# A change to a kernel

A Trainium2 kernel in Tile. Each change is traced through the code before it is run; then its result is given, and at the end why.

## The inputs

From the reference program:

~~~python
D_MODEL = 1024
BATCH = 1
SEQ = 1024
DEPTH = 2
N_MEM = 256
X_HEADS = 4
X_HEAD_DIM = 128
X_WIDTH = X_HEADS * X_HEAD_DIM
MLA_HEADS = 12
QK_NOPE = 128
QK_ROPE = 64
V_HEAD = 128
Q_LORA = 384
KV_LORA = 256
ROPE_THETA = 10000.0
MIX_WIDTH = MLA_HEADS * V_HEAD
INNER = MIX_WIDTH + X_WIDTH
RWKV_HEAD = 64
RWKV_HEADS = MIX_WIDTH // RWKV_HEAD
DECAY_LORA = 64
ICLR_LORA = 64
GN_EPS = 64e-5
NORM_EPS = 1e-6
Q_BLOCK = 128
N_MIXERS = 2
N_MLA = (DEPTH + 1) // 2
N_RWKV = DEPTH // 2
MLA_IN = Q_LORA + KV_LORA + QK_ROPE + X_WIDTH + INNER
RWKV_SHIFT = 3 * MIX_WIDTH + DECAY_LORA + ICLR_LORA
RWKV_IN = RWKV_SHIFT + X_WIDTH + INNER
kernel_name = 'hybrid_mla_rwkv7_memxattn_gated'
_first_inputs = setup_inputs
_narrow_inputs = setup_inputs
~~~

The reference program's inputs, by name, type and shape:

~~~text
x: float32 [1, 1024, 1024]
mem: float32 [1, 256, 1024]
positions: int32 [1, 1024]
norm_g: float32 [2, 1024]
mem_norm_g: float32 [2, 1024]
w_mem_kv: float32 [2, 1024, 1024]
w_in_mla: float32 [1, 1024, 3264]
mla_q_norm_g: float32 [1, 384]
mla_kv_norm_g: float32 [1, 256]
mla_w_uq: float32 [1, 384, 2304]
mla_w_ukv: float32 [1, 256, 3072]
w_in_rwkv: float32 [1, 1024, 7296]
rwkv_mu: float32 [1, 4736]
rwkv_w0: float32 [1, 1536]
rwkv_w2: float32 [1, 64, 1536]
rwkv_a0: float32 [1, 1536]
rwkv_a2: float32 [1, 64, 1536]
rwkv_k_k: float32 [1, 1536]
rwkv_k_a: float32 [1, 1536]
rwkv_r_k: float32 [1, 1536]
rwkv_gn_w: float32 [1, 1536]
rwkv_gn_b: float32 [1, 1536]
w_out: float32 [2, 2048, 1024]
final_g: float32 [1024]
~~~

## The kernel

This version passes the check below. Parts that the changes do not touch are left out, as marked.

~~~python
from contextlib import ExitStack
import numpy as np
import concourse.bass as bass
from concourse import mybir
F32 = mybir.dt.float32
F32R = mybir.dt.float32r
BF16 = mybir.dt.bfloat16
I32 = mybir.dt.int32
AF = mybir.ActivationFunctionType
ALU = mybir.AluOpType
AX = mybir.AxisListType
PSUM = bass.MemoryType.PSUM
DRAM = bass.MemoryType.DRAM
P = 128
T = 512
S = 1024
D = 1024
NH = 12
C0 = float(np.exp(-0.5))
S0 = (10, 10, 0)
B0 = 12
MH = (12, 13, 14, 15)
EG = 1
AHEAD = 5
OP = 88
PRE = 28
SC, NM = 11, 11
F0 = ((20, 4), (21, 4), (22, 4), (23, 8), (24, 14), (25, 10))
F1 = ((24, 1), (25, 12), (26, 18), (27, 6))
ATT_SCALE = float(192.0 ** -0.5)
MEM_SCALE = float(128.0 ** -0.5)
NEG = -1.0e30
EPS_N, EPS_G = 1e-6, 64e-5
NEWTON = 3
TWO_PI = 6.283185307179586
HALF_PI = 1.5707963267948966
RC1 = 6.28125
RC2 = float(np.float32(round((TWO_PI - RC1) * 2.0**21) / 2.0**21))
RC3 = float(np.float32(TWO_PI - RC1 - RC2))
CCOL, CONES, CI, CB, CAM, CU = 0, 8, 16, 144, 272, 528
NCST = CU + 256
PNG, PMG, PFG, PQG, PKVG, PMU, PW0 = 0, 16, 32, 40, 43, 45, 82
PA0, PKK, PKA, PRK, PGW, PGB = PW0 + 12, PW0 + 24, PW0 + 36, PW0 + 48, PW0 + 60, PW0 + 72
NPRM = PW0 + 84
def interleave(*gens):
    live = [[0, n, g] for g, n in gens]
    while live:
        it = min(live, key=lambda x: (x[0] + 1) / x[1])
        it[0] += 1
        if next(it[2], "end") == "end":
            live.remove(it)
class Build:
    def __init__(self, tc, A, st):
        self.tc, self.nc, self.A = tc, tc.nc, A
        self.n = 0
        pool = lambda name, bufs, **kw: st.enter_context(tc.tile_pool(name=name, bufs=bufs, **kw))
        self.const = pool("const", 1)
        self.wp = pool("w", 4)
        self.w2p = pool("w2", 1)
        self.ws = pool("ws", 4)
        self.smp = pool("sm", 4)
        self.heap = pool("heap", 54)
        self.heap2 = pool("heap2", 12)
        self.mmp = pool("mmp", 2, space=PSUM)
        self.dram = pool("dram", 1, space=DRAM)
        self.ysp = [None, None]
        dt = lambda s: self.dram.tile([P, T], F32, tag=s, name=s)
        self.mkd = [[dt(f"mk{l}{i}") for i in range(2)] for l in range(2)]
        self.mvd = [[dt(f"mv{l}{i}") for i in range(2)] for l in range(2)]
        self.carry = [self.dram.tile([P, P], F32, tag=f"cr{p}", name=f"cr{p}") for p in range(NH)]
        self.setup()
    def name(self, s):
        self.n += 1
        return f"{s}_{self.n}"
    def g(self, shape=(P, T), dt=F32, s="g"):
        return self.heap.tile(list(shape), dt, tag="g", name=self.name(s))
    def e(self, s, dt=F32):
        return self.heap2.tile([P, T], dt, tag="e", name=self.name(s))
    def c(self, shape, dt, s):
        return self.const.tile(list(shape), dt, tag=s, name=s)
    def setup(self):
        nc, A = self.nc, self.A
        self.cst = self.c([P, NCST], F32, "cst")
        self.prm = self.c([P, NPRM], F32, "prm")
        nc.sync.dma_start(self.prm[:], A["prm"])
        nc.sync.dma_start(self.cst[:, :CB], A["cst"][:, :CB])
        self.ident = self.cst[:, CI : CI + P]
        self.ones = self.cst[:, CONES : CONES + 2]
        self.bones = self.cst[:, CB : CB + P]
        self.col = lambda i: self.cst[:, CCOL + i : CCOL + i + 1]
        self.omu = self.c([P, 37], F32, "omu")
        nc.vector.tensor_scalar(self.omu[:], self.prm[:, PMU : PMU + 37], -1.0, 1.0, ALU.mult, ALU.add)
        self.oka = self.c([P, 12], F32, "oka")
        nc.vector.tensor_scalar(self.oka[:], self.prm[:, PKA : PKA + 12], -1.0, 1.0, ALU.mult, ALU.add)
    def pc(self, i):
        return self.prm[:, i : i + 1]
    def split(self, hi, lo, src):
        self.nc.scalar.copy(hi, src)
        self.nc.vector.tensor_sub(lo, src, hi.bitcast(F32))
    def split_scaled(self, src, scale, s):
        hi, lo = self.g(dt=F32R, s=s + "h"), self.g(dt=F32R, s=s + "l")
        self.nc.scalar.activation(hi[:], src, AF.Copy, scale=scale)
        self.nc.vector.scalar_tensor_tensor(lo[:], src, scale, hi[:].bitcast(F32), ALU.mult, ALU.subtract)
        return hi, lo
    def split_g(self, src, s):
        hi, lo = self.g(dt=F32R, s=s + "h"), self.g(dt=F32R, s=s + "l")
        self.split(hi[:], lo[:], src)
        return hi, lo
    def weights(self, src, cols=1024, shared=False):
        nc = self.nc
        res = []
        for c in range(0, cols, T):
            n = min(T, cols - c)
            raw = self.wp.tile([P, T], F32, tag="wr", name=self.name("wr"))
            hi = self.ws.tile([P, T], F32R, tag="wh", name=self.name("wh"))
            lo = self.ws.tile([P, T], F32R, tag="wl", name=self.name("wl"))
            nc.sync.dma_start(raw[:, :n], src[:, c : c + n])
            nc.scalar.copy(hi[:, :n], raw[:, :n])
            sub = nc.vector.tensor_sub if shared and len(res) % 2 else nc.gpsimd.tensor_sub
# ... lines 120 to 122 left out
    def mm3(self, ps, a, b, start, stop):
        mm = self.nc.tensor.matmul
        mm(ps, a[0], b[0], start=start, stop=False)
        mm(ps, a[0], b[1], start=False, stop=False)
        mm(ps, a[1], b[0], start=False, stop=stop)
    def mmt(self):
        return self.mmp.tile([P, T], F32, tag="mm", name=self.name("mm"))
    def gemm(self, ps, w, x, K, cw=128, begin=True, end=True):
        per = T // cw
        for k in range(K):
            hi, lo = w[k // per]
            o = (k % per) * cw
            self.mm3(ps, (hi[:, o : o + cw], lo[:, o : o + cw]), x[k], begin and k == 0, end and k == K - 1)
    def squares(self, acc, x, N=T):
        nc = self.nc
        if acc is None:
            acc = self.g(s="sqa")
            nc.scalar.activation(acc[:, :N], x, AF.Square)
        else:
            sq = self.g(s="sqb")
            nc.scalar.activation(sq[:, :N], x, AF.Square)
            nc.vector.tensor_add(acc[:, :N], acc[:, :N], sq[:, :N])
        return acc
    def rsqrt(self, q, n):
        V = self.nc.vector
        y, x, u = q[:, :n], q[:, 8 : 8 + n], q[:, 16 : 16 + n]
        V.tensor_scalar(y.bitcast(I32), x.bitcast(I32), 1, None, ALU.arith_shift_right)
        V.tensor_scalar(y.bitcast(I32), y.bitcast(I32), -1.0, float(0x5F3759DF), ALU.mult, ALU.add)
        for _ in range(NEWTON):
            V.tensor_mul(u, y, y)
            V.scalar_tensor_tensor(u, u, -0.5, x, ALU.mult, ALU.mult)
            V.scalar_tensor_tensor(y, u, 1.5, y, ALU.add, ALU.mult)
    def rstd_rows(self, acc, width, aux, N=T):
        nc = self.nc
        n = 2 * N // P
        ps = aux()
        for i in range(0, n, 2):
            nc.tensor.matmul(ps[:, i : i + 2], acc[:, i * 64 : i * 64 + P], self.ones, start=True, stop=True)
        q = self.smp.tile([P, 24], F32, tag="n", bufs=2, name=self.name("n"))
        nc.vector.tensor_scalar(q[:, 8 : 8 + n], ps[:, :n], 1.0 / width, EPS_N, ALU.mult, ALU.add)
        self.rsqrt(q, n)
        w = self.g(s="rw")
        nc.vector.tensor_copy(w[:, :N].rearrange("p (i t) -> p i t", t=P), q[:, 0:n:2].unsqueeze(2).broadcast_to([P, n // 2, P]))
        return w
    def rstd_spread(self, w, aux, N=T, out=None):
        ps = aux()
        for i in range(0, N, P):
            self.nc.tensor.transpose(ps[:, i : i + P], w[:, i : i + P], self.ident)
        r = out or self.g(s="rstd")
        self.nc.scalar.copy(r[:, :N], ps[:, :N])
        return r
    def rstd(self, acc, width, aux, N=T, out=None):
        return self.rstd_spread(self.rstd_rows(acc, width, aux, N), aux, N, out)
    def normed(self, x, gcol, r, N=T):
        t = self.g(s="nrm")
        self.nc.vector.scalar_tensor_tensor(t[:, :N], x, self.pc(gcol), r[:, :N], ALU.mult, ALU.mult)
        return t
    def mem_load(self, aux):
        nc, A = self.nc, self.A
        raw = []
        for i in range(4):
            t = self.g(s="memr")
            nc.sync.dma_start(t[:], A["memT"][:, i * T : (i + 1) * T])
            raw.append(t)
        half = lambda k: raw[k // 2][:, (k % 2) * 256 : (k % 2) * 256 + 256]
        acc = None
        for k in range(8):
            acc = self.squares(acc, half(k), 256)
        return half, self.rstd(acc, D, aux, 256)
# ... lines 192 to 204 left out
    def mem_kv(self, l, ms):
# ... lines 206 to 228 left out
        for i, t in enumerate(mk):
            nc.sync.dma_start(self.mkd[l][i][:].rearrange("p (h m) -> p h m", h=2), t[:])
        for i, t in enumerate(mv):
            nc.sync.dma_start(self.mvd[l][i][:], t[:])
    def softmax(self, segs, out=None):
        nc = self.nc
        sm = self.smp.tile([P, 8], F32, tag="sm", name=self.name("sm"))
# ... lines 236 to 243 left out
        if n > 1:
            nc.vector.tensor_tensor(out=sm[:, 2:3], in0=sm[:, 2:3], in1=sm[:, 3:4], op=ALU.add)
        nc.vector.reciprocal(sm[:, 4:5], sm[:, 2:3])
        for p, (ps, own) in zip(out, segs):
            nc.vector.tensor_scalar_mul(p[:, :own], p[:, :own], sm[:, 4:5])
        return out
    def mem_attn(self, l, h, q, s_tile, pt_tile, o_tile):
        nc = self.nc
        raw = self.g(s="mkr")
        nc.sync.dma_start(raw[:, :256], self.mkd[l][h // 2][:, h % 2 * 256 : h % 2 * 256 + 256])
        src = self.mvd[l][h // 2][:].rearrange("p (b c) -> p b c", b=2)[:, :, h % 2 * P : h % 2 * P + P]
        nc.sync.dma_start(raw[:, 256:].rearrange("p (b c) -> p b c", b=2), src)
        k = self.g(dt=F32R, s="mks")
        self.split(k[:, :256], k[:, 256:], raw[:, :256])
# ... lines 258 to 276 left out
    def out_proj(self, l, hf, xin, fin, ring, tile, groups=((12, 16), (0, 4), (4, 8), (8, 12)), direct=None, held=None, held_tiles=()):
        nc, A = self.nc, self.A
        xs, acc, ys, kept, last = [], None, {}, [], len(groups) - 1
        def load(g):
            raw = []
            for k in range(*groups[g]):
                t = direct(k) if direct else None
                if t is None:
                    t = self.g(s="yr")
                    nc.sync.dma_start(t[:], self.ysp[l][k][hf][:])
                raw.append(t)
            for k, t in zip(range(*groups[g]), raw):
                hi, lo = ring(s="yh", dt=F32R), ring(s="yl", dt=F32R)
                self.split(hi[:], lo[:], t[:])
                ys[k] = (hi[:], lo[:])
        for g, (k0, k1) in enumerate(groups):
# ... lines 293 to 297 left out
            for m in range(8):
                if g == 0:
                    xs.append(self.g(s="xr"))
                    nc.sync.dma_start(xs[m][:], xin(m, hf))
                begin, end, first = True, True, k0
                if hold:
# ... lines 304 to 327 left out
    def norm_split(self, xs, acc, gcol, aux, second=0):
        nc = self.nc
        w = self.rstd_rows(acc, D, aux)
        yield None
        yield None
        r = self.rstd_spread(w, aux)
        for k, x in enumerate(xs):
            nc.vector.scalar_tensor_tensor(x[:], x[:], self.pc(gcol + k), r[:], ALU.mult, ALU.mult)
            hi, lo = ((self.e if k < second else self.g)(s=s, dt=F32R) for s in ("xnh", "xnl"))
            self.split(hi[:], lo[:], x[:])
            yield hi[:], lo[:]
    def layer0(self, ahead):
        nc, A, tc = self.nc, self.A, self.tc
        with ExitStack() as st:
            pool = lambda name, bufs, **kw: st.enter_context(tc.tile_pool(name=name, bufs=bufs, **kw))
# ... lines 343 to 346 left out
            b_tile = lambda: psb.tile([P, T], F32, tag="b", name=self.name("b"))
            t_tile = lambda: pst.tile([P, T], F32, tag="pt", name=self.name("pt"))
            o_tile = lambda: pso.tile([P, T], F32, tag="po", name=self.name("po"))
            tl = lambda shape, dt, s: lp.tile(list(shape), dt, tag=s, name=s)
            xn, rx = [], []
            def load_x(hf):
                raws = [self.g(s="x") for _ in range(8)]
                for k, t in enumerate(raws):
                    nc.sync.dma_start(t[:], A["xT"][k * P : k * P + P, hf * T : hf * T + T])
                yield
                acc, xs = None, []
# ... lines 358 to 371 left out
            def proj(i, hfs=(0, 1)):
                w = self.weights(A["wu0"][i])
                res = []
                for hf in hfs:
                    ps = self.mmt()
                    self.gemm(ps[:], w, xn[hf], 8)
                    t = self.e("u")
                    nc.vector.tensor_mul(t[:], ps[:], rx[hf][:])
                    res.append(t)
                return res
            raw = [[None] * 6 for _ in range(2)]
            def low(hf):
                for i in range(6):
                    w = opening.pop() if opening else self.weights(A["wu0"][i])
                    ps = self.mmt()
                    self.gemm(ps[:], w, xn[hf], 8)
                    t = raw[hf][i] = self.e("c")
                    nc.scalar.copy(t[:], ps[:])
                    nc.vector.tensor_mul(t[:], t[:], rx[hf][:])
                    yield
            def lora(i0, n, gcol, hf, alloc):
                acc = None
                for t in raw[hf][i0 : i0 + n]:
                    acc = self.squares(acc, t[:])
                r = self.rstd(acc, n * P, b_tile)
                res = []
                for i, t in enumerate(raw[hf][i0 : i0 + n]):
                    nc.vector.scalar_tensor_tensor(t[:], t[:], self.pc(gcol + i), r[:], ALU.mult, ALU.mult)
                    hi, lo = (alloc(f"c{x}{i0 + i}{hf}") for x in "hl")
                    self.split(hi[:], lo[:], t[:])
                    res.append((hi[:], lo[:]))
                return res
            cos, sin = tl([P, S], F32, "cos"), tl([P, S], F32, "sin")
            def tables(hf):
                pi = self.heap.tile([P, T], I32, tag="g", name=self.name("pos"))
                nc.sync.dma_start(pi[:], A["pos"][:, hf * T : hf * T + T].broadcast_to([P, T]))
                ang, n = self.g(s="ang"), self.g(s="rn")
                nc.vector.tensor_copy(ang[:], pi[:])
                nc.vector.tensor_scalar_mul(ang[:], ang[:], self.col(0))
                nc.vector.tensor_scalar_mul(n[:], ang[:], 1.0 / TWO_PI)
                ni = self.heap.tile([P, T], I32, tag="g", name=self.name("ni"))
                nc.vector.tensor_copy(ni[:], n[:])
                nc.vector.tensor_copy(n[:], ni[:])
                for rc in (RC1, RC2, RC3):
                    nc.vector.scalar_tensor_tensor(ang[:], n[:], -rc, ang[:], ALU.mult, ALU.add)
                for sg in (1.0, -1.0):
                    nc.vector.tensor_scalar(n[:], ang[:], sg, TWO_PI / 2, ALU.mult, ALU.is_gt)
                    nc.vector.scalar_tensor_tensor(ang[:], n[:], -sg * TWO_PI, ang[:], ALU.mult, ALU.add)
                nc.vector.tensor_scalar(ang[:], ang[:], 3.1415925, -3.1415925, ALU.min, ALU.max)
                sl = slice(hf * T, hf * T + T)
                nc.scalar.activation(sin[:, sl], ang[:], AF.Sin)
                nc.vector.tensor_scalar_mul(sin[:, sl], sin[:, sl], self.col(4))
                nc.vector.scalar_tensor_tensor(n[:], ang[:], -1.0, ang[:], ALU.mult, ALU.max)
                nc.scalar.activation(cos[:, sl], n[:], AF.Sin, bias=self.col(3), scale=-1.0)
            def rope(q, hf):
                sl = slice(hf * T, hf * T + T)
                sw, t = self.g(s="rs"), self.g(s="rt")
                for b in range(4):
                    nc.sync.dma_start(sw[32 * b : 32 * b + 32, :], q[32 * (b ^ 1) : 32 * (b ^ 1) + 32, :])
                nc.vector.tensor_mul(t[:], q[:], cos[:, sl])
                nc.gpsimd.tensor_mul(sw[:], sw[:], sin[:, sl])
                nc.vector.tensor_add(t[:], t[:], sw[:])
                return t
            idb, msk = tl([P, P], BF16, "idb"), tl([P, P], BF16, "msk")
            self.ysp[0] = [[self.dram.tile([P, T], F32, tag=f"y0_{k}_{hf}", name=f"y0_{k}_{hf}") for hf in range(2)] for k in range(16)]
            gsp = [[self.dram.tile([P, T], F32, tag=f"g0_{k}_{hf}", name=f"g0_{k}_{hf}") for hf in range(2)] for k in range(16)]
            cq, ckv, kr = [], [], []
            def lows(hf):
                cq.append(lora(0, 3, PQG, hf, lambda s: tl([P, T], F32R, s)))
                yield
                ckv.append(lora(3, 2, PKVG, hf, lambda s: self.g(dt=F32R, s=s)))
                yield
                kr.append((tl([P, T], F32R, f"krh{hf}"), self.g(dt=F32R, s="krl")))
                self.split(kr[hf][0][:], kr[hf][1][:], rope(raw[hf][5], hf)[:])
                yield
            opening = [self.weights(A["wu0"][0])]
            for _ in load_x(0):
                pass
            later = load_x(1)
            next(later)
            steps = low(0)
            next(steps)
            next(steps)
            nc.sync.dma_start(self.cst[:, CB:], A["cst"][:, CB:])
            nc.vector.tensor_copy(idb[:], self.ident)
            nc.gpsimd.memset(msk[:], 0.0)
# ... lines 458 to 461 left out
            def gate(m):
                res = proj(10 + m)
                for t in res:
                    nc.scalar.activation(t[:], t[:], AF.Silu)
                return res
            def mem_heads():
                for h in range(4):
# ... lines 469 to 472 left out
                    for hf in range(2):
                        q = (qs[hf][0][:], qs[hf][1][:])
                        po = self.mem_attn(0, h, q, b_tile, t_tile, o_tile)
                        y = self.g(s="y")
                        nc.vector.tensor_mul(y[:], po[:], gates[hf][:])
                        nc.sync.dma_start(self.ysp[0][12 + h][hf][:], y[:])
                        yield
            def gates():
                for m in range(12):
                    for hf, t in enumerate(gate(m)):
                        nc.sync.dma_start(gsp[m][hf][:], t[:])
                    yield
            tables(0)
# ... lines 486 to 488 left out
            def memory():
                mem.extend(self.mem_load(b_tile))
                ms.append(self.mem_norm(0, *mem))
                yield
                tables(1)
                yield
# ... lines 495 to 502 left out
            heads = [dict() for _ in range(NH)]
            def project(h):
                hp, hd = h // 2, heads[h]
                rot = []
                if h % 2 == 0:
                    w = self.weights(A["wuq"][12 + hp], 384)
                    hd["qr"], heads[h + 1]["qr"] = [], []
                    for hf in range(2):
                        ps = self.mmt()
                        self.gemm(ps[:], w, cq[hf], 3)
                        q = self.g(s="rq")
                        nc.scalar.activation(q[:], ps[:], AF.Copy, scale=ATT_SCALE)
                        rot.append(rope(q, hf))
                        yield
                hd["qn"], hd["kn"] = [], []
                w = self.weights(A["wuq"][h], 384)
                for hf in range(2):
                    ps = self.mmt()
                    self.gemm(ps[:], w, cq[hf], 3)
                    hd["qn"].append(self.split_scaled(ps[:], ATT_SCALE, "qn"))
                    yield
                w = self.weights(A["wkn"][h], 256)
                for hf in range(2):
                    ps = self.mmt()
                    self.gemm(ps[:], w, ckv[hf], 2)
                    hd["kn"].append(self.split_g(ps[:], "kn"))
                    yield
                for t in rot:
                    a, b = self.g(dt=F32R, s="qsa"), self.g(dt=F32R, s="qsb")
                    nc.scalar.copy(a[0:64, :], t[0:64, :])
                    nc.scalar.copy(b[64:128, :], t[64:128, :])
                    nc.gpsimd.tensor_sub(a[64:128, :], t[0:64, :], a[0:64, :].bitcast(F32))
                    nc.gpsimd.tensor_sub(b[0:64, :], t[64:128, :], b[64:128, :].bitcast(F32))
                    hd["qr"].append(a)
                    heads[h + 1]["qr"].append(b)
                if h % 2 == 0:
                    w = self.weights(A["wv"][hp], 512)[0]
                    hd["v"] = heads[h + 1]["v"] = []
                    for tb in range(4):
                        ps = self.mmt()
                        for j in range(2):
                            t0 = (tb % 2 * 2 + j) * P
                            for k in range(2):
                                c = ckv[tb // 2][k]
                                self.mm3(
                                    ps[:, j * 256 : j * 256 + 256],
                                    (c[0][:, t0 : t0 + P], c[1][:, t0 : t0 + P]),
                                    (w[0][:, k * 256 : k * 256 + 256], w[1][:, k * 256 : k * 256 + 256]),
                                    k == 0,
                                    k == 1,
                                )
                        hd["v"].append(self.split_g(ps[:], "v"))
                        yield
            def scores(h, gq):
                hd = heads[h]
                hf, nk = gq // 2, (gq + 1) * 256
                mm = nc.tensor.matmul
                res = []
                for j in range(2):
                    q0 = gq % 2 * 256 + j * P
                    own = nk - (1 - j) * P
                    qh, ql = (x[:, q0 : q0 + P] for x in hd["qn"][hf])
                    qs = hd["qr"][hf][:, q0 : q0 + P]
                    segs = []
                    for kh in range((nk + T - 1) // T):
                        k0 = kh * T
                        full = min(T, nk - k0)
                        n = min(T, max(own - k0, 256))
                        kn = hd["kn"][kh]
                        ps = b_tile()
                        o = ps[:, :n]
                        mm(o, qh, kn[0][:, :n], start=True, stop=False)
                        mm(o, qh, kn[1][:, :n], start=False, stop=False)
                        mm(o, ql, kn[0][:, :n], start=False, stop=False)
                        mm(o, qs, kr[kh][0][:, :n], start=False, stop=False)
                        last = k0 + full == nk
                        mm(o, qs, kr[kh][1][:, :n], start=False, stop=not last)
                        if last:
                            mm(ps[:, own - k0 - P : own - k0], idb[:], msk[:], start=False, stop=True)
                        segs.append((ps, min(T, own - k0)))
                    res.append(self.softmax(segs, [self.e("p") for _ in segs]))
                return res
            def values(h, gq, pr):
                hd = heads[h]
                nk = (gq + 1) * 256
                if gq % 2 == 0:
                    hd["gt"], hd["y"] = self.g(s="gt"), self.g(s="y")
                    nc.sync.dma_start(hd["gt"][:], gsp[h][gq // 2][:])
                po = o_tile()
                def products(kb2, hl, diag):
                    for i in range(2):
                        kb = kb2 * 2 + i
                        v = hd["v"][kb // 2]
                        o, c = (kb % 2) * 256 + h % 2 * P, (i ^ diag) * 256
                        self.mm3(
                            po[:, :256],
                            (v[0][:, o : o + P], v[1][:, o : o + P]),
                            (hl[0][:, c : c + 256], hl[1][:, c : c + 256]),
                            kb == 0,
                            kb == nk // P - 1,
                        )
                behind = None
                for kb2 in range(nk // 256):
                    pt, diag = t_tile(), int(kb2 == gq)
                    for i in range(2):
                        for j in range(2):
                            o, kb = (i ^ diag) * 256 + j * P, kb2 * 2 + i
                            if diag and o == 0:
                                continue
                            src = pr[j][kb // 4][:, kb % 4 * P : kb % 4 * P + P]
                            nc.tensor.transpose(pt[:, o : o + P], src, self.ident)
                    hl = self.g(dt=F32R, s="pth"), self.g(dt=F32R, s="ptl")
                    if diag:
                        for t in hl:
                            nc.gpsimd.memset(t[:, :P].bitcast(F32), 0.0)
                    z = diag * P
                    self.split(hl[0][:, z:], hl[1][:, z:], pt[:, z:])
                    if behind:
                        products(*behind)
                    behind = kb2, hl, diag
                products(*behind)
                sl = slice(gq % 2 * 256, gq % 2 * 256 + 256)
                nc.vector.tensor_mul(hd["y"][:, sl], po[:, :256], hd["gt"][:, sl])
                if gq % 2 == 1:
                    nc.sync.dma_start(self.ysp[0][h][gq // 2][:], hd["y"][:])
            def attend():
                tasks = [(h, gq) for h in range(NH) for gq in range(4)]
                ahead = 2
                prs = [scores(*t) for t in tasks[:ahead]]
                for i, t in enumerate(tasks):
                    if i + ahead < len(tasks):
                        prs.append(scores(*tasks[i + ahead]))
                    yield
                    values(*t, prs[i])
                    yield
            for _ in project(0):
                pass
            for _ in project(1):
                pass
            att = attend()
            for h in range(NH):
                nxt = project(h + 2) if h + 2 < NH else iter(())
                for i in range(8):
                    if h * 8 + i == OP:
                        ahead()
                    next(att)
                    next(nxt, None)
                for _ in nxt:
                    pass
    def layer1(self, x1, first, second):
        nc, A, tc = self.nc, self.A, self.tc
        with ExitStack() as st:
            pool = lambda name, bufs, **kw: st.enter_context(tc.tile_pool(name=name, bufs=bufs, **kw))
            lp = pool("l1", 1)
            ip = pool("l1i", 1)
            psa = pool("l1a", 2, space=PSUM)
            psb = pool("l1b", 1, space=PSUM)
            psc = pool("l1c", 1, space=PSUM)
            psx = pool("l1x", 1, space=PSUM)
            psy = pool("l1y", 1, space=PSUM)
            a_tile = lambda: psa.tile([P, T], F32, tag="a", name=self.name("a"))
            b_tile = lambda: psb.tile([P, T], F32, tag="b", name=self.name("b"))
            c_tile = lambda: psc.tile([P, T], F32, tag="c", name=self.name("c"))
            y_tile = lambda: psy.tile([P, T], F32, tag="y", name=self.name("y"))
            x_tile = lambda: psx.tile([P, T], F32, tag="x", name=self.name("mm"))
            tl = lambda shape, dt, s: lp.tile(list(shape), dt, tag=s, name=s)
            rmask = tl([P, T], BF16, "rmask")
            nc.gpsimd.memset(rmask[:], 1.0)
            nc.gpsimd.memset(rmask[:].rearrange("p (c t) -> p c t", t=64)[:, :, 0:1], 0.0)
            prev = tl([P, 37], F32, "prev")
            nc.vector.memset(prev[:], 0.0)
            ARs = [tl([P, 8, 256], F32, f"AR{i}") for i in range(3)]
            XTs = [tl([P, 8, 64], F32, f"XT{i}") for i in range(2)]
            U2 = tl([P, 4, P], F32, "U2")
            for t in ARs + XTs + [U2]:
                nc.gpsimd.memset(t[:], 0.0)
            self.ysp[1] = [[self.dram.tile([P, T], F32, tag=f"y1_{k}_{hf}", name=f"y1_{k}_{hf}") for hf in range(2)] for k in range(16)]
            am = self.cst[:, CAM : CAM + 256]
            env = dict(rmask=rmask, am=am, ip=ip, a_tile=a_tile, b_tile=b_tile, c_tile=c_tile, y_tile=y_tile)
            xns, twa = [None, None], [tl([P, T], F32R, f"twa{i}") for i in range(2)]
            items = [dict(AR=ARs[i % 3], XT=XTs[i % 2], U2=U2, p=i % NH, hf=i // NH, twa=twa) for i in range(2 * NH)]
            def proj(i, hf, tile=self.mmt):
                w = self.weights(A["wu1"][i])
                ps = tile()
                self.gemm(ps[:], w, xns[hf], 8)
                return ps
            def shifted(i, hf):
                ps = proj(i, hf)
                t = self.g(s="u")
                nc.scalar.activation(t[:], ps[:], AF.Copy, scale=self.omu[:, i : i + 1])
                mu = self.pc(PMU + i)
                nc.vector.scalar_tensor_tensor(t[:, 1:], ps[:, : T - 1], mu, t[:, 1:], ALU.mult, ALU.add)
                pv = prev[:, i : i + 1]
                nc.vector.scalar_tensor_tensor(t[:, 0:1], pv, mu, t[:, 0:1], ALU.mult, ALU.add)
                if hf == 0:
                    nc.vector.tensor_copy(pv, ps[:, T - 1 :])
                return t
            def begin(hf):
                def load(k):
                    t = self.g(s="x1")
                    nc.sync.dma_start(t[:], x1(k, 1))
                    return t
                xs = first[0][0] if hf == 0 else map(load, range(8))
                xns[hf] = []
                for x in self.norm_split(xs, first[hf][1], PNG + 8, a_tile, 6 * hf):
                    if x:
                        xns[hf].append(x)
                    yield
            def low_rank(hf):
                wa, (tw, ta) = shifted(36, hf), twa
                nc.scalar.activation(wa[0:64, :], wa[0:64, :], AF.Tanh)
                nc.scalar.copy(tw[0:64, :], wa[0:64, :])
                nc.scalar.copy(ta[64:128, :], wa[64:128, :])
                nc.vector.tensor_sub(tw[64:128, :], wa[0:64, :], tw[0:64, :].bitcast(F32))
                nc.vector.tensor_sub(ta[0:64, :], wa[64:128, :], ta[64:128, :].bitcast(F32))
            def gate(m, hf, tile=self.mmt):
                ps = proj(41 + m, hf, tile)
                sg = self.g(s="sg")
                nc.scalar.activation(sg[:], ps[:], AF.Sigmoid)
                nc.vector.tensor_mul(sg[:], ps[:], sg[:])
                return sg
            def gated(m, hf, mix, sg):
                nc.vector.tensor_mul(sg[:], mix, sg[:])
                nc.sync.dma_start(self.ysp[1][m][hf][:], sg[:])
            def project(i):
                d = items[i]
                for j, n in enumerate("rkv"):
                    d[n] = shifted(12 * j + d["p"], d["hf"])
                    yield
            def early_gates(*its):
                for i in its:
                    items[i]["sg"] = gate(items[i]["p"], items[i]["hf"])
                    yield
            def scan(i):
                d = items[i]
                if "sg" not in d:
                    d["sg"] = gate(d["p"], d["hf"])
                    yield
                yield from self.scan(d, env)
                yield
            def norm(i):
                d = items[i]
                yield from self.norm(d, env)
                nc.sync.dma_start(self.ysp[1][d["p"]][d["hf"]][:], d["sg"][:])
                yield
            def mem_head(h, hf):
                ps = proj(37 + h, hf, x_tile)
                q = self.split_scaled(ps[:], MEM_SCALE, "qm")
                yield
                sg = gate(12 + h, hf, x_tile)
                yield
                po = self.mem_attn(1, h, (q[0][:], q[1][:]), a_tile, a_tile, x_tile)
                gated(12 + h, hf, po[:], sg)
            def finish(hf):
                res = [[], None]
                def fin(m, t, acc):
                    res[0].append(t)
                    res[1] = acc
                tile = lambda: (self.mmt if now[0] >= N else x_tile)()
                if hf == 0:
                    yield from self.out_proj(1, hf, x1, fin, self.g, tile)
                else:
                    groups = ((12, 16), (0, 4), (4, 8), (8, 10), (10, 11), (11, 12))
                    direct = lambda k: items[NH + k]["sg"] if 8 <= k < 12 else None
                    tiles = (self.mmt, self.mmt, x_tile, a_tile, a_tile, b_tile)
                    rest = iter((c_tile, y_tile))
                    turn = lambda: next(rest)() if now[0] > N + 3 else tile()
                    yield from self.out_proj(1, hf, x1, fin, self.e, turn, groups, direct, 3, tiles)
                w = self.rstd_rows(res[1], D, self.mmt)
                yield
                yield
                r = self.rstd_spread(w, self.mmt)
                for m, x in enumerate(res[0]):
                    nc.vector.scalar_tensor_tensor(x[:], x[:], self.pc(PFG + m), r[:], ALU.mult, ALU.mult)
                    nc.sync.dma_start(A["out"][m * P : m * P + P, hf * T : hf * T + T], x[:])
                    yield
                yield
            def part(gen, n):
                for _ in range(n):
                    next(gen, None)
                    yield
            N, now = 2 * NH, [0]
            stages = [(project, 4), (lambda i: self.prep(items[i], env), 18), (lambda i: self.invert(items[i], env), 13), (scan, SC), (norm, NM)]
            extra = {}
            add = lambda step, gen, n: extra.setdefault(step, []).append((gen, n + 1))
            for step, n in enumerate(S0):
                add(step, part(second, n), n)
            halves = [finish(0), finish(1)]
            for h in range(4):
                add(8 + h, mem_head(h, 0), 3)
                add(MH[h], mem_head(h, 1), 3)
            add(NH - 1, early_gates(9, 10, 11), 3)
            if EG:
                add(N - 1, early_gates(21, 22, 23), 3)
            for step, n in F0:
                add(step, part(halves[0], n), n)
            for step, n in F1:
                add(step, part(halves[1], n), n)
            interleave((part(second, B0), B0), (begin(0), 10))
            low_rank(0)
            other = begin(1)
            add(NH - 1, part(other, 8), 8)
            for step in range(N + 4):
                now[0] = step
                if step == NH:
                    for _ in other:
                        pass
                gens = []
                for i, (f, n) in reversed(list(enumerate(stages))):
                    if 0 <= step - i < N:
                        gens.append((f(step - i), n))
                interleave(*gens, *extra.get(step, []))
                if step == NH:
                    low_rank(1)
            now[0] = N + 4
            for g in halves:
                for _ in g:
                    pass
    def prep(self, d, env):
        p, r, k, v, AR = (d[x] for x in ("p", "r", "k", "v", "AR"))
        twa = d["twa"]
        rmask, am, a_tile = (env[x] for x in ("rmask", "am", "a_tile"))
        nc = self.nc
        mm = nc.tensor.matmul
        V, G, ACT = nc.vector, nc.gpsimd, nc.scalar
        ck = lambda t: t[:].rearrange("p (c t) -> p c t", t=64)
        w2, wh, wl = (self.w2p.tile([P, 256], dt, tag=s, name=self.name(s)) for s, dt in (("w2", F32), ("w2h", F32R), ("w2l", F32R)))
        nc.sync.dma_start(w2[:], self.A["w2a2"][p])
        ACT.copy(wh[:], w2[:])
        G.tensor_sub(wl[:], w2[:], wh[:].bitcast(F32))
        sig, a = self.g(s="sig"), self.g(s="a")
        for j, (t, bias) in enumerate(((sig, PW0), (a, PA0))):
            ps = a_tile()
            mm(ps[:], wh[:, j * P : j * P + P], twa[j][:], start=True, stop=False)
            mm(ps[:], wl[:, j * P : j * P + P], twa[j][:], start=False, stop=True)
            ACT.activation(t[:], ps[:], AF.Sigmoid, bias=self.pc(bias + p))
        yield
        sq = self.g(s="sq")
        ACT.activation(sq[:], k[:], AF.Square, scale=self.pc(PKK + p))
        ps = a_tile()
        for i in range(4):
            mm(ps[:, 2 * i : 2 * i + 2], sq[:, i * P : i * P + P], self.bones[:, 32:96:32], start=True, stop=True)
        n = self.smp.tile([P, 24], F32, tag="n", bufs=2, name=self.name("n"))
        V.tensor_scalar_max(n[:, 8:16], ps[:, 0:8], 1e-24)
        self.rsqrt(n, 8)
        V.tensor_copy(sq[:].rearrange("p (i v) -> p i v", v=64), n[:, 0:8].unsqueeze(2).broadcast_to([P, 8, 64]))
        ps = a_tile()
        for i in range(4):
            nc.tensor.transpose(ps[:, i * P : i * P + P], sq[:, i * P : i * P + P], self.ident)
        yield
        kk = sq
        V.scalar_tensor_tensor(kk[:], k[:], self.pc(PKK + p), ps[:], ALU.mult, ALU.mult)
        rk = self.g(s="rk")
        V.tensor_scalar(rk[:], a[:], self.pc(PKA + p), self.oka[:, p : p + 1], ALU.mult, ALU.add)
        V.tensor_mul(k[:], rk[:], k[:])
        G.tensor_mul(a[:], a[:], kk[:])
        yield
        V.scalar_tensor_tensor(rk[:], r[:], self.pc(PRK + p), k[:], ALU.mult, ALU.mult)
        L, Dm, Dx = self.g(s="L"), self.g(s="Dm"), sig
        V.tensor_tensor_scan(L[:], rmask[:], sig[:], 0.0, ALU.mult, ALU.add)
        mid = ck(L)[:, :, 31:32]
        V.tensor_tensor(out=ck(Dm), in0=ck(L), in1=mid.broadcast_to([P, 8, 64]), op=ALU.subtract)
        V.tensor_sub(Dx[:], Dm[:], sig[:])
        f = self.smp.tile([P, 16], F32, tag="f", name=self.name("f"))
        dend = ck(Dm)[:, :, 63:64].rearrange("p c o -> p (c o)")
        lmid = mid.rearrange("p c o -> p (c o)")
        V.tensor_tensor(out=f[:, 0:7], in0=dend[:, 0:7], in1=lmid[:, 1:8], op=ALU.add)
        V.tensor_copy(f[:, 7:8], dend[:, 7:8])
        V.tensor_copy(f[:, 8:9], lmid[:, 0:1])
# ... lines 872 to 880 left out
        BK = [self.g([P, 4, P], s="BK") for _ in range(2)]
        SAV, BKT, AM = [], [], []
        for hd in range(2):
            rows, c0 = slice(hd * 64, hd * 64 + 64), hd * 64
            V.scalar_tensor_tensor(AR[rows, :, c0 : c0 + 64], ck(kk)[rows], -1.0, ck(Dx)[rows], ALU.mult, ALU.mult)
            V.tensor_mul(AR[rows, :, 128 + c0 : 128 + c0 + 64], ck(r)[rows], ck(L)[rows])
        for i in range(2):
            cs = slice(i * 4, i * 4 + 4)
            V.tensor_mul(BK[i][:, :, 0:64], ck(a)[:, cs], ck(Dm)[:, cs])
            V.tensor_mul(BK[i][:, :, 64:128], ck(k)[:, cs], ck(Dm)[:, cs])
# ... lines 891 to 920 left out
        sysd = self.dram.tile([2, 16, 32, 32], F32, tag=f"sys{p % 2}", name=self.name("sysd"))
        inv = self.g([P, 16, 32], s="inv")
        A21 = inv[0:32]
        for b in range(2):
            for i in range(4):
                src = AM[i][32 * b : 32 * b + 32, :, 0:128].rearrange("p c (h t) -> p c h t", h=2)
                dst = sysd[b, 4 * i : 4 * i + 4].rearrange("(c h) r t -> r c h t", h=2)
                for c in range(2):
                    nc.sync.dma_start(dst[:, c], src[:, c, :, 32 * b : 32 * b + 32])
        for i in range(4):
            src = AM[i][0:32, :, 0:128].rearrange("p c (h t) -> p c h t", h=2)
            ACT.copy(A21[:, 4 * i : 4 * i + 4, :].rearrange("p (c h) t -> p c h t", h=2), src[:, :, :, 32:64])
        d.update(f=f, SAV=SAV, BKT=BKT, AM=AM, bonus=bonus, inv=inv, sysd=sysd)
    def invert(self, d, env):
        XT, U2, inv, sysd = (d[x] for x in ("XT", "U2", "inv", "sysd"))
        A21 = inv[0:32]
        ip, b_tile = env["ip"], env["b_tile"]
        nc = self.nc
        mm = nc.tensor.matmul
        V, G, ACT = nc.vector, nc.gpsimd, nc.scalar
        As = ip.tile([P, 32, 32], F32, tag="As", name=self.name("As"))
        nc.sync.dma_start(
            As[:].rearrange("p a b -> p (a b)"),
            sysd[:].rearrange("b s r t -> (b s) (r t)").unsqueeze(1).broadcast_to([32, 4, 1024]),
        )
        U = ip.tile([P, 32, 8], F32, tag="U", name=self.name("U"))
        tmp = ip.tile([P, 32, 8], F32, tag="tmp", name=self.name("tmp"))
        E = V
        E.tensor_copy(U[:].rearrange("p a b -> p (a b)"), self.cst[:, CU : CU + 256])
        for u in range(31, 0, -1):
# ... lines 951 to 957 left out
            )
            E.tensor_tensor(out=U[:, 0:u, i0:8], in0=U[:, 0:u, i0:8], in1=tmp[:, 0:u, 0:n], op=ALU.add)
        yield
        Uc = [inv[32:64], inv[64:96]]
# ... lines 962 to 973 left out
        for q in range(4):
# ... lines 975 to 977 left out
            )
        for hd in range(2):
            r0 = hd * 64
            for b in range(2):
                V.tensor_copy(
                    XT[r0 + 32 * b : r0 + 32 * b + 32, :, 32 * b : 32 * b + 32],
                    Uc[b].rearrange("p (c h) t -> p c h t", h=2)[:, :, hd, :],
                )
        ps = b_tile()
# ... lines 987 to 1000 left out
        for g4 in range(4):
            mm(ps[0:32, g4 * P : g4 * P + P], M1[:, g4, :], U2[:, g4, :], start=True, stop=True)
        for hd in range(2):
            src = ps[0:32, :].rearrange("p (c h t) -> p c h t", h=2, t=32)
            ACT.copy(XT[hd * 64 : hd * 64 + 32, :, 32:64], src[:, :, hd, :])
    def scan(self, d, env):
        p, hf, AR, XT, f, SAV, BKT, AM = (d[x] for x in ("p", "hf", "AR", "XT", "f", "SAV", "BKT", "AM"))
        c_tile, y_tile = env["c_tile"], env["y_tile"]
        nc = self.nc
        mm = nc.tensor.matmul
        V, G, ACT = nc.vector, nc.gpsimd, nc.scalar
        ck = lambda t: t[:].rearrange("p (c t) -> p c t", t=64)
        S0 = self.g([P, 4, P], s="S0")
        cur = S0[:, 0, :]
        if hf == 1:
            nc.sync.dma_start(cur, self.carry[p][:])
            V.tensor_scalar_mul(cur, cur, f[:, 8:9])
        Y = self.g([P, 4, P], s="yT")
        for i in range(2):
            py = y_tile()
            for j in range(4):
# ... lines 1022 to 1028 left out
                gm = self.smp.tile([P, P], F32, tag="gm", bufs=2, name=self.name("gm"))
# ... lines 1030 to 1043 left out
                else:
                    sc = self.smp.tile([P, P], F32, tag="sc", bufs=3, name=self.name("sc"))
                    ACT.activation(sc[:], cur, AF.Copy, scale=fc)
                    V.scalar_tensor_tensor(new, pn[:, :P], fc, sc[:], ALU.mult, ALU.add)
                cur = new
                if c == 7 and hf == 0:
                    nc.sync.dma_start(self.carry[p][:], cur)
                yield
            src = py[:].rearrange("p (a c f) -> p a c f", a=2, c=2)
            for b in range(2):
                for hd in range(2):
                    ACT.copy(
                        Y[b * 64 : b * 64 + 64, 2 * i : 2 * i + 2, hd * 64 : hd * 64 + 64],
                        src[hd * 64 : hd * 64 + 64, :, b, hd * 64 : hd * 64 + 64],
                    )
        d["Y"] = Y
    def norm(self, d, env):
        p, bonus, Y, sg, y_tile = d["p"], d["bonus"], d["Y"], d["sg"], env["y_tile"]
        nc = self.nc
        V, G, ACT = nc.vector, nc.gpsimd, nc.scalar
        yg = Y[:].rearrange("p i (h v) -> p (i h) v", h=2)
        m = self.smp.tile([P, 24], F32, tag="m", bufs=2, name=self.name("m"))
        wide = lambda x: x.unsqueeze(2).broadcast_to([P, 8, 64])
        V.tensor_reduce(m[:, 0:8], yg, AX.X, ALU.add)
        V.scalar_tensor_tensor(yg, wide(m[:, 0:8]), -1.0 / 64, yg, ALU.mult, ALU.add)
        ys = self.g([P, 8, 64], s="ys")
        ACT.activation(ys[:], yg, AF.Square)
        V.tensor_reduce(m[:, 8:16], ys[:], AX.X, ALU.add)
        V.tensor_scalar(m[:, 8:16], m[:, 8:16], 1.0 / 64, EPS_G, ALU.mult, ALU.add)
        self.rsqrt(m, 8)
        yield
# ... lines 1075 to 1077 left out
        for i in range(4):
            nc.tensor.transpose(ps[:, i * P : i * P + P], Y[:, i, :], self.ident)
        V.scalar_tensor_tensor(bonus[:], ps[:], self.pc(PGW + p), bonus[:], ALU.mult, ALU.add)
        V.scalar_tensor_tensor(sg[:], bonus[:], self.pc(PGB + p), sg[:], ALU.add, ALU.mult)
def trunk(tc, A):
    with ExitStack() as st:
        b = Build(tc, A, st)
        nc = b.nc
        x1d = [[b.dram.tile([P, T], F32, tag=f"x1_{m}_{hf}", name=f"x1_{m}_{hf}") for hf in range(2)] for m in range(8)]
        xT = lambda m, hf: A["xT"][m * P : m * P + P, hf * T : hf * T + T]
        x1 = lambda m, hf: x1d[m][hf][:]
        first = [[[], None], [[], None]]
        def keep(hf):
            def fin(m, t, acc):
                nc.sync.dma_start(x1(m, hf), t[:])
                first[hf][0].append(t)
                first[hf][1] = acc
            return fin
        halves = [b.out_proj(0, hf, xT, keep(hf), (b.g, b.e)[hf], b.mmt) for hf in range(2)]
        b.layer0(lambda: next(halves[0]))
        for i, _ in enumerate(halves[0]):
            if i == PRE:
                next(halves[1])
        b.layer1(x1, first, halves[1])
def host_constants():
# ... lines 1103 to 1118 left out
    c[:, CCOL] = np.tile(freq, 4)
# ... lines 1120 to 1122 left out
def layout(inp):
    a = {k: np.asarray(v) for k, v in inp.items()}
    con = np.ascontiguousarray
    def blocks(w, cw=128):
        K, N = w.shape[0] // P, w.shape[1] // cw
        return con(w.reshape(K, P, N, cw).transpose(2, 1, 0, 3).reshape(N, P, K * cw))
# ... lines 1129 to 1157 left out
def kernel(**inputs):
# ... lines 1159 to 1163 left out
    for name, a in layout(inputs).items():
        key = f"in_{name}_dram"
        arrays[key] = a
        aps[name] = nc.dram_tensor(key, a.shape, mybir.dt.from_np(a.dtype), kind="ExternalInput").ap()
    aps["out"] = nc.dram_tensor("out_0_dram", (D, S), F32, kind="ExternalOutput").ap()
# ... lines 1169 to 1173 left out
~~~

## The check

Each version is built for the chip and then run in the instruction-level simulator with its race detector on. The run must end, and the outputs must be finite and agree with the reference within bounds. A version can fail by a data race, a semaphore race, a deadlock, NaN or inf, wrong values, a read of memory that it has not written, or a refusal by the build. The simulator fills memory that was never written with NaN and refuses most reads of bytes that still belong to an earlier tile. Tile gives a tile its slot at its first write; tiles of one tag take their slots in the order in which the code first writes them, while other ready work may be reordered; a deadlock over slots is found when the kernel is built.

## Change 1, to the kernel above

~~~diff
--- before.py
+++ after.py
@@ -22,9 +22,10 @@
 MH = (12, 13, 14, 15)
 EG = 1
 AHEAD = 5
+MG = (8, 9, 10, 11)
 OP = 88
 PRE = 28
-SC, NM = 11, 11
+ST = (4, 18, 13, 11, 11)
 F0 = ((20, 4), (21, 4), (22, 4), (23, 8), (24, 14), (25, 10))
 F1 = ((24, 1), (25, 12), (26, 18), (27, 6))
 ATT_SCALE = float(192.0 ** -0.5)
@@ -620,11 +621,13 @@
                     if behind:
                         products(*behind)
                     behind = kb2, hl, diag
-                products(*behind)
-                sl = slice(gq % 2 * 256, gq % 2 * 256 + 256)
-                nc.vector.tensor_mul(hd["y"][:, sl], po[:, :256], hd["gt"][:, sl])
-                if gq % 2 == 1:
-                    nc.sync.dma_start(self.ysp[0][h][gq // 2][:], hd["y"][:])
+                def finish():
+                    products(*behind)
+                    sl = slice(gq % 2 * 256, gq % 2 * 256 + 256)
+                    nc.vector.tensor_mul(hd["y"][:, sl], po[:, :256], hd["gt"][:, sl])
+                    if gq % 2 == 1:
+                        nc.sync.dma_start(self.ysp[0][h][gq // 2][:], hd["y"][:])
+                return finish
             def attend():
                 tasks = [(h, gq) for h in range(NH) for gq in range(4)]
                 ahead = 2
@@ -632,9 +635,13 @@
                 for i, t in enumerate(tasks):
                     if i + ahead < len(tasks):
                         prs.append(scores(*tasks[i + ahead]))
-                    yield
-                    values(*t, prs[i])
-                    yield
+                    if i:
+                        finish()
+                    yield
+                    finish = values(*t, prs[i])
+                    yield
+                finish()
+                yield
             for _ in project(0):
                 pass
             for _ in project(1):
@@ -782,14 +789,14 @@
                     next(gen, None)
                     yield
             N, now = 2 * NH, [0]
-            stages = [(project, 4), (lambda i: self.prep(items[i], env), 18), (lambda i: self.invert(items[i], env), 13), (scan, SC), (norm, NM)]
+            stages = [(project, ST[0]), (lambda i: self.prep(items[i], env), ST[1]), (lambda i: self.invert(items[i], env), ST[2]), (scan, ST[3]), (norm, ST[4])]
             extra = {}
             add = lambda step, gen, n: extra.setdefault(step, []).append((gen, n + 1))
             for step, n in enumerate(S0):
                 add(step, part(second, n), n)
             halves = [finish(0), finish(1)]
             for h in range(4):
-                add(8 + h, mem_head(h, 0), 3)
+                add(MG[h], mem_head(h, 0), 3)
                 add(MH[h], mem_head(h, 1), 3)
             add(NH - 1, early_gates(9, 10, 11), 3)
             if EG:
~~~

### Trace

1. The diff, hunk by hunk.
 - Constants: `MG = (8, 9, 10, 11)` is new, and `SC, NM = 11, 11` becomes `ST = (4, 18, 13, 11, 11)`.
 - `values`: the tail (last `products`, the multiply into `hd["y"]`, the store to `ysp[0]`) moves into a closure `finish`, which is returned. It touches `po`, the last `hl` pair and the head's `v` tiles (both tag `g`), `gt`, `y` and the DRAM `ysp[0][h][hf]` tiles.
 - `attend`: `finish()` of the previous task runs after the next `scores`, and one more `finish()` and `yield` follow the loop.
 - `stages`: the counts come from `ST`.
 - `add(8 + h, ...)` becomes `add(MG[h], ...)`.

2. Constants. The stage weights were 4, 18, 13, SC = 11 and NM = 11; `ST[0..4]` gives 4, 18, 13, 11, 11. `8 + h` for h = 0..3 gives 8, 9, 10, 11, which is `MG`. Layer 1 is traced identically. Among the printed lines, `SC` and `NM` were read only in the replaced `stages` line. Neutral.

3. Closure binding. Does a late `finish` see another task's variables? `behind`, `po`, `hd`, `gq`, `h` and `products` are locals of one `values` call, so each closure holds its own. In `attend`, i = 0 skips `finish()`, and `finish` is assigned before i = 1 uses it. `finish` in `layer1` is another scope. Closed by scope.

4. Accumulation in `po`. For gq = 0 there is one trip, so all products (kb = 0 and 1) are in `finish`. For gq = 3 the trips kb2 = 1..3 issue kb = 0..5 in `values`, and `finish` issues kb = 6 and 7, with stop at kb = 7. Can another group enter that bank between them? The next code is `scores`, which writes `b_tile`, and `project`, which writes `mmt`; these are other pools. The next `o_tile` is first written in the following `values` (for gq = 0, only in the `finish` it returns), and `finish()` stands before that call. So in traced order one `po` is open at a time, whatever the left-out buffer count of `pso`. The Trainium skill says a matmul with `first_mm` clears has_written bits over its bank and quadrants; here no such matmul reaches the open bank. Closed.

5. Heap slots, tag `g`, 54 of them. Could the held `hl`, `gt`, `y` cause a slot deadlock? Permanent: `ckv` 2 × 2 × 2 = 8 and `krl` 2, so 10.
 - Odd head h, at the start of its eight steps: head h has already spent qn[0] and qr[0], leaving 7; head h+1 has 10; qr for h+2 has 2; two v groups have 16. That is 45, plus 4 deferred = 49.
 - Step 1 finishes the deferred task (45), then `project` adds qn: 47. Step 2, `values` gq = 0, adds `gt`, `y` and `hl`: 51, then qn: 53. Step 3 scores gq = 3 and finishes gq = 0, dropping 7 and 2: 44, then kn: 46. Step 4, `values` gq = 1, briefly holds two `hl` pairs: 50, keeps 48, then kn: 50. Step 5 finishes it: 46. Step 6, gq = 2, reaches 52 and keeps 50. Step 7 drops to 45; step 8 reaches 49.
 - Even head: it starts near 35 and ends, after the tail of `project` allocates v, at 10 + 7 + 10 + 2 + 16 + 4 = 49.
 The printed allocations reach at most 53, so this closes narrowly.

6. Probability tiles, tag `e`, 12 of them. `scores(i+2)` still comes before `values(i)`. All transposes that read `pr` remain inside `values`; the products in `finish` read only `hl` and `v`. Three tasks hold at most 4 + 4 + 2 = 10. The lifetimes did not grow. Closed.

7. The `gt` and `y` lifetimes inside a head. For gq = 2, `values` replaces `hd["gt"]` and `hd["y"]`. Is gq = 1 finished first? At i for gq = 2, `finish()` of gq = 1 runs after `scores` and before the yield, so it precedes the replacement. `finish` reads `hd["y"]` at call time and still finds the old tile. Closed.

8. How often is `attend` resumed? Each task yields twice: 48 tasks give 96 yields, and the new last `yield` makes 97. The driver is printed whole: `for h in range(NH)`, `for i in range(8)`, `next(att)`, which is 12 × 8 = 96 calls.
 - Call 1: scores of task 2, then the first yield.
 - Call 2: `finish = values(...)` of task 0, then the second yield.
 - Call 3: scores of task 3, `finish()` of task 0, yield.
 - Call 95: i = 47, no scores, `finish()` of task 46, yield.
 - Call 96: `finish = values(11, 3)`, then yield number 96.
 The statement `finish()` after the loop needs call 97. Does anything else drain `att`? `for _ in nxt: pass` drains `project`, not `att`, and `layer1` begins directly after. Closing an abandoned generator does not execute the code after its yield. So the last task's `finish` never runs.

9. What is missing. Task 47 is (h, gq) = (11, 3). Its lost tail holds products for kb = 6 and 7, the multiply into `y[:, 256:512]`, and `nc.sync.dma_start(self.ysp[0][h][gq // 2][:], hd["y"][:])` to `ysp[0][11][1]`. Does another line write that tile? `mem_heads` writes `ysp[0][12 + h]`, indices 12..15. The gq = 1 task of head 11 writes `ysp[0][11][0]`. No printed line writes `y0_11_1`.

10. Who reads it? `trunk` builds `b.out_proj(0, hf, ...)` for hf 0 and 1 with the default groups and no `direct`. Group `(8, 12)` contains k = 11, and `load` does `nc.sync.dma_start(t[:], self.ysp[l][k][hf][:])` with l = 0, hf = 1. The second half is run through `part(second, ...)` in layer 1 and begun by `next(halves[1])`. Its left-out lines govern when groups load, but the feature requires every group, so the DMA reads a DRAM tile that has had no write.

11. The earlier `ahead()` at OP = 88. It runs at h = 11, i = 0, before task (10, 3) is finished. It advances half 0, whereas that pending store is `ysp[0][10][1]` of half 1. Its later store is traced in call 89. No fault here.

12. Weighing. The heap is tight but fits, and the PSUM order holds. The missing 97th resume is certain on every schedule: `y0_11_1` is read unwritten. Were the read let through, the NaN fill would spread through the output projection, but the unwritten read comes first. The forecast is a read of memory that nothing wrote.

Verdict before the run: it reads memory that it has not written, or goes out of bounds (chance of passing: 3 in 100).

### Result

The version produced NaN or inf.

~~~text
NonfiniteError: y0_11_1_164 has 65536 nan elements, 100%
~~~

## Trying a fix

Steps 8 to 10 found this. `y0_11_1` in the message is `ysp[0][11][1]`; 65536 nan elements are its P × T = 128 × 512, 100% unwritten. The driver must resume `att` once more, inside `layer0`'s pools; draining it there keeps every deferral.

~~~diff
--- before.py
+++ after.py
@@ -657,4 +657,6 @@
                 for _ in nxt:
                     pass
+            for _ in att:
+                pass
     def layer1(self, x1, first, second):
         nc, A, tc = self.nc, self.A, self.tc
~~~

The drain makes call 97, which runs the products for kb = 6 and 7, the multiply and the store of `hd["y"]`, before any code of `layer1`. No new tile is allocated between the last `values` and its `finish`, so that tail follows the original order. The build already accepted the other 47 deferrals. The remaining risk is a slot deadlock from the last tiles' longer lives, or a value fault that the NaN hid; both look small. Chance of passing: 94 in 100.

The patched version passed the check.

The pass confirms that draining `att` runs the lost tail and that slots suffice; it was not run on a chip. The patch cures the fault, gives up none of the change and adds no order beyond the original tail's. "The driver must resume `att` once more" is too strong: `attend` could call `finish()` for its last task before that task's second `yield`.

## Why change 1 failed

The code decides the case: text after a generator's last reached `yield` does not run unless the generator is resumed again. Before the change `values` did its own products, multiply and store, so 96 resumes were enough. A chip would be harmed by the failing version: the code never stores that tile, so the projection would use whatever the DRAM held (not run).

The trace in hindsight. The cause was right: step 8 decided it, and step 9 named the very tile. The kind of failure was not: step 12's "the unwritten read comes first" is not what the run reported; the message is a `NonfiniteError` on the tile's contents.

Step 5's "it starts near 35" is false: an even head starts at 10 + 7 + 10 + 8 + 2 + 4 = 41, where the 2 are the old v group's last pair, which the deferred `finish` still reads; 35 holds only once that pair and the deferred 4 go. Its 53 peak recounts. Step 5 also leaves out what `ahead()` allocates, partly in left-out lines; the patched version settles the doubt about slots. Step 10 leaned on left-out lines of `out_proj`, and the named tile bears it out. Step 8's "`layer1` begins directly after" is false as an order of execution: `trunk` first runs the rest of `halves[0]` and the `next(halves[1])` at `PRE`. Neither resumes `att`, so the finding stands.

To carry over. When work is deferred past a generator's final `yield`, count its yields against the driver's `next` calls and check that some resume or drain reaches the deferred code before its store is needed.
